# Reordering the projection items at the start of the first GLA pair: value, gate, head 0, the dt/low-rank item, head 1

A Trainium2 kernel in Tile, reviewed for correctness before it was run.

## The reference

~~~python
import math
import jax, jax.numpy as jnp
from jax import lax
import numpy as np
D_MODEL = 1024
BATCH = 1
SEQ = 512
DEPTH = 2
CHUNK = 64
Q_BLOCK = 128
ROPE_THETA = 500000.0
EPS = 1e-6
GLA_HEADS = 4
GLA_KEY_DIM = D_MODEL // 2
GLA_VAL_DIM = D_MODEL
GLA_DK = GLA_KEY_DIM // GLA_HEADS
GLA_DV = GLA_VAL_DIM // GLA_HEADS
GLA_LOW_RANK = 16
GLA_GATE_NORMALIZER = 16.0
SSM_D_INNER = 2 * D_MODEL
SSM_HEAD_DIM = 64
SSM_HEADS = SSM_D_INNER // SSM_HEAD_DIM
SSM_GROUPS = 4
SSM_HEADS_PER_GROUP = SSM_HEADS // SSM_GROUPS
SSM_STATE = 128
SSM_CONV_W = 4
SSM_BC_WIDTH = SSM_GROUPS * SSM_STATE
SSM_CONV_DIM = SSM_D_INNER + 2 * SSM_BC_WIDTH
DIFF_HEADS = 8
DIFF_HEAD_DIM = 64
DIFF_V_DIM = 2 * DIFF_HEAD_DIM
DIFF_QK_WIDTH = DIFF_HEADS * 2 * DIFF_HEAD_DIM
DIFF_V_WIDTH = DIFF_HEADS * DIFF_V_DIM
ROT_DIM = DIFF_HEAD_DIM // 4
DIFF_SUBLN_EPS = 1e-5
N_BRANCHES = 3
D_FF = 4 * D_MODEL
IN_SPLITS = (GLA_KEY_DIM, GLA_KEY_DIM, GLA_VAL_DIM, GLA_LOW_RANK, GLA_VAL_DIM,
             SSM_D_INNER, SSM_CONV_DIM, SSM_HEADS,
             DIFF_QK_WIDTH, DIFF_QK_WIDTH, DIFF_V_WIDTH,
             N_BRANCHES * D_MODEL)
IN_COLS = (GLA_KEY_DIM + GLA_KEY_DIM + GLA_VAL_DIM + GLA_LOW_RANK + GLA_VAL_DIM
           + SSM_D_INNER + SSM_CONV_DIM + SSM_HEADS
           + DIFF_QK_WIDTH + DIFF_QK_WIDTH + DIFF_V_WIDTH + N_BRANCHES * D_MODEL)
kernel_name = 'hybrid_gated_gla_ssd_diffattn_trunk'
F32 = jnp.float32
def _rms(x, eps=EPS):
    xf = x.astype(F32)
    return xf * lax.rsqrt(jnp.mean(xf * xf, axis=-1, keepdims=True) + eps)
def rmsnorm(x, g):
    return (_rms(x) * g.astype(F32)).astype(x.dtype)
def _split_points():
    pts = []
    acc = 0
    for s in IN_SPLITS[:-1]:
        acc += s
        pts.append(acc)
    return pts
def segsum(t):
    T = t.shape[-1]
    tr = jnp.broadcast_to(t[..., :, None], t.shape + (T,))
    strict = jnp.tril(jnp.ones((T, T), bool), -1)
    cs = jnp.cumsum(jnp.where(strict, tr, 0.0), axis=-2)
    return jnp.where(jnp.tril(jnp.ones((T, T), bool)), cs, -jnp.inf)
def gla_mixer(q, k, v, gk_low, g_out, w_gk2, b_gk, norm_g):
    bsz, s_len, _ = q.shape
    nc = s_len // CHUNK
    gk = jax.nn.log_sigmoid(gk_low.astype(F32) @ w_gk2.astype(F32) + b_gk.astype(F32)) / GLA_GATE_NORMALIZER
    def to_chunks(t, d):
        return t.astype(F32).reshape(bsz, nc, CHUNK, GLA_HEADS, d).transpose(1, 0, 3, 2, 4)
    qc = to_chunks(q, GLA_DK) * (GLA_DK ** -0.5)
    kc = to_chunks(k, GLA_DK)
    vc = to_chunks(v, GLA_DV)
    bc = jnp.cumsum(to_chunks(gk, GLA_DK), axis=-2)
    causal = jnp.tril(jnp.ones((CHUNK, CHUNK), bool))
    def step(state, inp):
        qi, ki, vi, bi = inp
        o_inter = jnp.einsum('bhcd,bhde->bhce', qi * jnp.exp(bi), state)
        rel = bi[:, :, :, None, :] - bi[:, :, None, :, :]
        decay = jnp.exp(jnp.where(causal[:, :, None], rel, -jnp.inf))
        scores = jnp.einsum('bhid,bhjd,bhijd->bhij', qi, ki, decay)
        o = o_inter + jnp.einsum('bhij,bhje->bhie', scores, vi)
        b_last = bi[:, :, -1:, :]
        state = state * jnp.exp(b_last)[:, :, 0, :, None] + jnp.einsum(
            'bhcd,bhce->bhde', ki * jnp.exp(b_last - bi), vi)
        return state, o
    s0 = jnp.zeros((bsz, GLA_HEADS, GLA_DK, GLA_DV), F32)
    _, o = lax.scan(step, s0, (qc, kc, vc, bc))
    o = o.transpose(1, 0, 3, 2, 4).reshape(bsz, s_len, GLA_HEADS, GLA_DV)
    g = g_out.astype(F32).reshape(bsz, s_len, GLA_HEADS, GLA_DV)
    o = _rms(o) * norm_g.astype(F32) * jax.nn.silu(g)
    return o.reshape(bsz, s_len, GLA_VAL_DIM).astype(q.dtype)
def ssd_mixer(z, xbc, dt_raw, conv_w, conv_b, dt_bias, a_log, d_skip, norm_g):
    bsz, s_len, _ = z.shape
    nc = s_len // CHUNK
    G, R, P, N = SSM_GROUPS, SSM_HEADS_PER_GROUP, SSM_HEAD_DIM, SSM_STATE
    xp = jnp.pad(xbc.astype(F32), ((0, 0), (SSM_CONV_W - 1, 0), (0, 0)))
    conv = conv_b.astype(F32)
    for i in range(SSM_CONV_W):
        conv = conv + xp[:, i:i + s_len, :] * conv_w[i].astype(F32)
    xbc = jax.nn.silu(conv)
    xs = xbc[..., :SSM_D_INNER]
    bm = xbc[..., SSM_D_INNER:SSM_D_INNER + SSM_BC_WIDTH]
    cm = xbc[..., SSM_D_INNER + SSM_BC_WIDTH:]
    dt = jax.nn.softplus(dt_raw.astype(F32) + dt_bias.astype(F32))
    a = -jnp.exp(a_log.astype(F32))
    x_c = xs.reshape(bsz, nc, CHUNK, G, R, P)
    dtc = dt.reshape(bsz, nc, CHUNK, G, R)
    xdt = x_c * dtc[..., None]
    bc = bm.reshape(bsz, nc, CHUNK, G, N)
    cc = cm.reshape(bsz, nc, CHUNK, G, N)
    da = (dtc * a.reshape(G, R)).transpose(0, 3, 4, 1, 2)
    a_cum = jnp.cumsum(da, axis=-1)
    lmat = jnp.exp(segsum(da))
    y_diag = jnp.einsum('bclgn,bcsgn,bgrcls,bcsgrp->bclgrp', cc, bc, lmat, xdt)
    decay_states = jnp.exp(a_cum[..., -1:] - a_cum)
    states = jnp.einsum('bclgn,bgrcl,bclgrp->bcgrpn', bc, decay_states, xdt)
    states = jnp.concatenate([jnp.zeros_like(states[:, :1]), states], axis=1)
    chunk_decay = jnp.exp(segsum(jnp.pad(a_cum[..., -1], ((0, 0), (0, 0), (0, 0), (1, 0)))))
    states = jnp.einsum('bgrzc,bcgrpn->bzgrpn', chunk_decay, states)[:, :-1]
    y_off = jnp.einsum('bclgn,bcgrpn,bgrcl->bclgrp', cc, states, jnp.exp(a_cum))
    y = y_diag + y_off + x_c * d_skip.astype(F32).reshape(G, R)[:, :, None]
    y = y.reshape(bsz, s_len, SSM_D_INNER) * jax.nn.silu(z.astype(F32))
    y = _rms(y.reshape(bsz, s_len, G, SSM_D_INNER // G)).reshape(bsz, s_len, SSM_D_INNER)
    return (y * norm_g.astype(F32)).astype(z.dtype)
def partial_rope(t, cos, sin):
    half = ROT_DIM // 2
    t1 = t[..., :half]
    t2 = t[..., half:ROT_DIM]
    return jnp.concatenate([t1 * cos - t2 * sin, t2 * cos + t1 * sin, t[..., ROT_DIM:]], axis=-1)
def diff_mixer(q, k, v, positions, lq1, lk1, lq2, lk2, norm_g, lambda_init):
    bsz, s_len, _ = q.shape
    nb = s_len // Q_BLOCK
    q = q.astype(F32).reshape(bsz, s_len, DIFF_HEADS, 2, DIFF_HEAD_DIM)
    k = k.astype(F32).reshape(bsz, s_len, DIFF_HEADS, 2, DIFF_HEAD_DIM)
    v = v.astype(F32).reshape(bsz, s_len, DIFF_HEADS, DIFF_V_DIM)
    inv_freq = ROPE_THETA ** (-jnp.arange(0, ROT_DIM, 2, dtype=F32) / ROT_DIM)
    ang = positions.astype(F32)[..., None] * inv_freq
    cos = jnp.cos(ang)[:, :, None, None, :]
    sin = jnp.sin(ang)[:, :, None, None, :]
    q = partial_rope(q, cos, sin)
    k = partial_rope(k, cos, sin)
    lam = (jnp.exp(jnp.sum(lq1.astype(F32) * lk1.astype(F32)))
           - jnp.exp(jnp.sum(lq2.astype(F32) * lk2.astype(F32))) + lambda_init)
    qb = q.reshape(bsz, nb, Q_BLOCK, DIFF_HEADS, 2, DIFF_HEAD_DIM).transpose(1, 0, 3, 4, 2, 5)
    kt = k.transpose(0, 2, 3, 1, 4)
    vt = v.transpose(0, 2, 1, 3)
    key_chunk = jnp.arange(s_len) // CHUNK
    scale = DIFF_HEAD_DIM ** -0.5
    def attend(args):
        q_blk, blk = args
        q_chunk = (blk * Q_BLOCK + jnp.arange(Q_BLOCK)) // CHUNK
        allowed = key_chunk[None, :] <= q_chunk[:, None]
        s = jnp.einsum('bhtqd,bhtkd->bhtqk', q_blk, kt) * scale
        p = jax.nn.softmax(jnp.where(allowed, s, -jnp.inf), axis=-1)
        w = p[:, :, 0] - lam * p[:, :, 1]
        return jnp.einsum('bhqk,bhkd->bhqd', w, vt)
    o = lax.map(attend, (qb, jnp.arange(nb)))
    o = o.transpose(1, 0, 3, 2, 4).reshape(bsz, s_len, DIFF_HEADS, DIFF_V_DIM)
    o = _rms(o, DIFF_SUBLN_EPS) * norm_g.astype(F32) * (1.0 - lambda_init)
    return o.reshape(bsz, s_len, DIFF_V_WIDTH).astype(positions.dtype if False else jnp.result_type(norm_g))
def setup_inputs(seed: int = 0) -> dict:
    key = jax.random.key(seed)
    ks = jax.random.split(key, 32)
    def nrm(k, shape, scale):
        return jax.random.normal(k, shape, F32) * scale
    x = jax.random.normal(ks[0], (BATCH, SEQ, D_MODEL), F32)
    offset = jax.random.randint(ks[1], (BATCH,), 0, 4096, dtype=jnp.int32)
    positions = offset[:, None] + jnp.arange(SEQ, dtype=jnp.int32)[None, :]
    dt = jnp.exp(jax.random.uniform(ks[10], (DEPTH, SSM_HEADS), F32, math.log(1e-3), math.log(1e-1)))
    return {
        'x': x,
        'positions': positions,
        'norm_mix_g': 1.0 + nrm(ks[2], (DEPTH, D_MODEL), 0.01),
        'w_in': nrm(ks[3], (DEPTH, D_MODEL, IN_COLS), D_MODEL ** -0.5),
        'b_gate': nrm(ks[4], (DEPTH, N_BRANCHES * D_MODEL), 0.01),
        'gla_w_gk2': nrm(ks[5], (DEPTH, GLA_LOW_RANK, GLA_KEY_DIM), GLA_LOW_RANK ** -0.5),
        'gla_b_gk': nrm(ks[6], (DEPTH, GLA_KEY_DIM), 0.01),
        'gla_norm_g': 1.0 + nrm(ks[7], (DEPTH, GLA_DV), 0.01),
        'ssm_conv_w': nrm(ks[8], (DEPTH, SSM_CONV_W, SSM_CONV_DIM), SSM_CONV_W ** -0.5),
        'ssm_conv_b': nrm(ks[9], (DEPTH, SSM_CONV_DIM), 0.01),
        'ssm_dt_bias': dt + jnp.log(-jnp.expm1(-dt)),
        'ssm_a_log': jnp.log(jax.random.uniform(ks[11], (DEPTH, SSM_HEADS), F32, 1.0, 16.0)),
        'ssm_d': 1.0 + nrm(ks[12], (DEPTH, SSM_HEADS), 0.01),
        'ssm_norm_g': 1.0 + nrm(ks[13], (DEPTH, SSM_D_INNER), 0.01),
        'diff_lq1': nrm(ks[14], (DEPTH, DIFF_HEAD_DIM), 0.1),
        'diff_lk1': nrm(ks[15], (DEPTH, DIFF_HEAD_DIM), 0.1),
        'diff_lq2': nrm(ks[16], (DEPTH, DIFF_HEAD_DIM), 0.1),
        'diff_lk2': nrm(ks[17], (DEPTH, DIFF_HEAD_DIM), 0.1),
        'diff_norm_g': 1.0 + nrm(ks[18], (DEPTH, DIFF_V_DIM), 0.01),
        'w_br_gla': nrm(ks[19], (DEPTH, GLA_VAL_DIM, D_MODEL), GLA_VAL_DIM ** -0.5),
        'w_br_ssm': nrm(ks[20], (DEPTH, SSM_D_INNER, D_MODEL), SSM_D_INNER ** -0.5),
        'w_br_diff': nrm(ks[21], (DEPTH, DIFF_V_WIDTH, D_MODEL), DIFF_V_WIDTH ** -0.5),
        'w_out': nrm(ks[22], (DEPTH, D_MODEL, D_MODEL), D_MODEL ** -0.5),
        'norm_mlp_g': 1.0 + nrm(ks[23], (DEPTH, D_MODEL), 0.01),
        'w_mlp_up': nrm(ks[24], (DEPTH, D_MODEL, D_FF), D_MODEL ** -0.5),
        'w_mlp_down': nrm(ks[25], (DEPTH, D_FF, D_MODEL), D_FF ** -0.5),
        'norm_final_g': 1.0 + nrm(ks[26], (D_MODEL,), 0.01),
    }
def reference(x, positions, norm_mix_g, w_in, b_gate, gla_w_gk2, gla_b_gk, gla_norm_g,
              ssm_conv_w, ssm_conv_b, ssm_dt_bias, ssm_a_log, ssm_d, ssm_norm_g,
              diff_lq1, diff_lk1, diff_lq2, diff_lk2, diff_norm_g,
              w_br_gla, w_br_ssm, w_br_diff, w_out, norm_mlp_g, w_mlp_up, w_mlp_down,
              norm_final_g):
    bsz, s_len, _ = x.shape
    pts = _split_points()
    for l in range(DEPTH):
        h = rmsnorm(x, norm_mix_g[l])
        proj = h @ w_in[l]
        (a_q, a_k, a_v, a_gk, a_g, b_z, b_xbc, b_dt,
         c_q, c_k, c_v, gate_logits) = jnp.split(proj, pts, axis=-1)
        y_gla = gla_mixer(a_q, a_k, a_v, a_gk, a_g, gla_w_gk2[l], gla_b_gk[l], gla_norm_g[l])
        y_ssm = ssd_mixer(b_z, b_xbc, b_dt, ssm_conv_w[l], ssm_conv_b[l], ssm_dt_bias[l],
                          ssm_a_log[l], ssm_d[l], ssm_norm_g[l])
        lambda_init = 0.8 - 0.6 * math.exp(-0.3 * l)
        y_diff = diff_mixer(c_q, c_k, c_v, positions, diff_lq1[l], diff_lk1[l], diff_lq2[l],
                            diff_lk2[l], diff_norm_g[l], lambda_init)
        gates = jax.nn.sigmoid((gate_logits + b_gate[l]).astype(F32))
        gates = gates.reshape(bsz, s_len, N_BRANCHES, D_MODEL).astype(x.dtype)
        mixed = (gates[:, :, 0] * (y_gla @ w_br_gla[l])
                 + gates[:, :, 1] * (y_ssm @ w_br_ssm[l])
                 + gates[:, :, 2] * (y_diff.astype(x.dtype) @ w_br_diff[l]))
        x = x + mixed @ w_out[l]
        h = rmsnorm(x, norm_mlp_g[l])
        x = x + jnp.square(jax.nn.relu(h @ w_mlp_up[l])) @ w_mlp_down[l]
    return rmsnorm(x, norm_final_g)
_first_inputs = setup_inputs
def setup_inputs(seed=0):
    import zlib
    import numpy as np
    out = dict(_first_inputs(seed))
    spreads = {}
    factors = {'norm_mix_g': 3.727,
     'b_gate': 8.0,
     'gla_b_gk': 8.0,
     'gla_norm_g': 30.759,
     'ssm_conv_b': 30.304,
     'ssm_d': 64.0,
     'ssm_norm_g': 64.0,
     'diff_norm_g': 64.0,
     'norm_mlp_g': 17.586,
     'norm_final_g': 31.711,
     'diff_lk1': 3.432}
    for name, (base, spread) in spreads.items():
        noise = np.random.default_rng([zlib.crc32(name.encode()), seed]).standard_normal(out[name].shape)
        drawn = base * np.exp(spread * noise) if base else spread * noise
        out[name] = __import__('jax').numpy.asarray(drawn.astype(out[name].dtype))
    for name, factor in factors.items():
        out[name] = (out[name] * factor).astype(out[name].dtype)
    return out
_narrow_inputs = setup_inputs
def setup_inputs(seed=0):
    out = dict(_narrow_inputs(seed))
    wider = {'gla_b_gk': 3.24,
     'gla_norm_g': 6.53,
     'ssm_d': 12.0,
     'ssm_norm_g': 8.48,
     'diff_norm_g': 10.18,
     'norm_mlp_g': 4.09,
     'norm_final_g': 6.37}
    for name, times in wider.items():
        mean = out[name].mean()
        out[name] = (mean + times * (out[name] - mean)).astype(out[name].dtype)
    return out
_drawn_inputs = setup_inputs
def setup_inputs(seed=0):
    import zlib
    import numpy as np
    out = dict(_drawn_inputs(seed))
    spreads = {}
    factors = {}
    for name, (base, spread) in spreads.items():
        noise = np.random.default_rng([zlib.crc32(name.encode()), seed]).standard_normal(out[name].shape)
        drawn = base * np.exp(spread * noise) if base else spread * noise
        out[name] = __import__('jax').numpy.asarray(drawn.astype(out[name].dtype))
    for name, factor in factors.items():
        out[name] = (out[name] * factor).astype(out[name].dtype)
    return out
~~~

## The kernel before

This version passed the check below.

Parts that the change does not touch are left out, as marked.

~~~python
import heapq
import math
from bisect import insort
from contextlib import ExitStack
import numpy as np
import concourse.bass as bass
import concourse.tile as tile
from concourse import mybir
from concourse.masks import make_identity
F32 = mybir.dt.float32
F32R = mybir.dt.float32r
I32 = mybir.dt.int32
U8 = mybir.dt.uint8
AF = mybir.ActivationFunctionType
ALU = mybir.AluOpType
AX = mybir.AxisListType
PSUM = bass.MemoryType.PSUM
DRAM = bass.MemoryType.DRAM
P = 128
S = 512
D = 1024
NT = S // P
KT = D // P
DEPTH = 2
D_FF = 4096
EPS = 1e-6
SUB_EPS = 1e-5
THETA = 500000.0
O_Q, O_K, O_V, O_GK, O_G = 0, 512, 1024, 2048, 2064
O_Z, O_X, O_B, O_C, O_DT = 3088, 5136, 7184, 7696, 8208
O_CQ, O_CK, O_CV, O_GATE = 8240, 9264, 10288, 11312
C_CONVW, C_CONVB = 0, 96
PATTERN = ["x0 z0 x1 z1 b g c z2 x2 z3 x3 g"] * 4
DIFF = ['ggggvkqkqkqkq', 'vkqkqkqkq']
C_MIX, C_MLP, C_BG, C_GK, C_DN, C_SN = 120, 128, 136, 160, 164, 165
N_COLS = 181
NEG = -1.0e30
# ... lines 38 to 49 left out
HOP = 0.22
SLACK, LAG, BACK, AHEAD = 0.4, 0.15, 6.0, 28
POOL_MARGIN = 0.5
QN = 6
FETCH = 4.5
WAKE = 14
DBANKS, MBANKS = 6, 5
LEAD = 2
LAT = {"V": 0.13, "A": 0.1, "G": 0.05}
# ... lines 59 to 74 left out
class Model:
# ... lines 76 to 162 left out
    def probe(self, lanes, t, c):
        while True:
            t0 = t
            for e in lanes:
# ... lines 167 to 204 left out
class Ring:
    def __init__(self, model, pool, bufs):
        self.model, self.pool, self.bufs = model, pool, bufs
    def tile(self, shape, dt, name, bufs=None):
        bufs = bufs or self.bufs
        t = self.pool.tile(shape, dt, name=name, bufs=bufs)
# ... lines 211 to 230 left out
class Flow:
# ... lines 232 to 250 left out
    def take(self, tag, shape, dt=F32):
        home = self.home[tag]
        assert all(self.spare(t) for t in self.limits[tag]), tag
        b = Buf(self, tag, self.pool[tag].tile(shape, dt, name=home, bufs=self.cap[home]))
# ... lines 255 to 269 left out
    def ok(self, w, at):
        if w is None:
            return True
        if isinstance(w, (int, float)):
            return w <= at
# ... lines 275 to 351 left out
    def dense(self):
# ... lines 353 to 377 left out
        except StopIteration:
            self.cur = self.hold = None
            w.free()
            if i == len(it.blocks) - 1:
                it.fin(it)
        return True
    def run(self):
        while True:
            self.model.flush(self.clock - BACK)
            for task in self.tasks:
# ... lines 388 to 467 left out
class Stacked(Weight):
    COLS = 112
# ... lines 470 to 482 left out
class Normed(Acts):
# ... lines 484 to 526 left out
    def use(self, r4):
        k, f = self.k, self.k.f
        nc = k.nc
        if self.apply:
            self.r4, self.r4h = [k.lp.tile([P, NT], F32, name=n) for n in ("r4", "r4h")]
# ... lines 532 to 574 left out
class Trunk:
# ... lines 576 to 594 left out
    def pool(self, name, bufs, **kw):
        return self.ctx.enter_context(self.tc.tile_pool(name=name, bufs=bufs, **kw))
    def act(self, out, in_, func, **kw):
        return self.nc.scalar.activation(out, in_, func, **kw)
    def ring(self, pool, shape, dt, name, bufs=2):
        t = pool.tile(shape, dt, name=name, bufs=bufs)
# ... lines 601 to 606 left out
    def setup(self):
        nc, a, tc = self.nc, self.a, self.tc
        c = self.const
        self.ident = c.tile([P, P], F32, name="ident")
        make_identity(self.tc.nc, self.ident)
        self.ones = c.tile([P, P], F32R, name="one_row")
        self.one_row = self.ones.bitcast(F32)
        nc.gpsimd.memset(self.one_row, 1.0)
        self.xt_dram = [self.dram.tile([KT, P, S], F32, name=f"xt{l}") for l in range(DEPTH)]
        self.gate_dram = [self.dram.tile([3 * KT, P, S], F32, name=f"gates{l}") for l in range(DEPTH)]
        self.low_dram = [self.dram.tile([16, S], F32, name=f"low{l}") for l in range(DEPTH)]
        self.rope_dram = self.dram.tile([2, P, S], F32, name="rope")
        self.ac_dram = [self.dram.tile([32, S], F32, name=f"acs{l}") for l in range(DEPTH)]
        self.cols = [c.tile([P, N_COLS], F32, name=f"cols{l}") for l in range(DEPTH)]
        self.fcol = c.tile([P, KT], F32, name="fcol")
        self.masks = c.tile([P, 5, 16], U8, name="masks")
        self.ident32 = c.tile([P, 32], F32, name="ident32")
    def load_cols(self, l, sp):
        nc, a = self.nc, self.a
        ra, rb, rm = [sp.tile([P, P], F32, name=f"{n}{l}") for n in ("ra", "rb", "rm")]
# ... lines 627 to 648 left out
    def make_masks(self, when):
# ... lines 650 to 655 left out
        for i, b in enumerate((16, 8, 4, 2, 1)):
            n = 64 // b
            mt = sp.tile([P, 64], F32, name=f"mt{i % 2}")
# ... lines 659 to 668 left out
    def more_cols(self, l, when):
# ... lines 670 to 674 left out
        rf = sp.tile([P, P], F32, name="rf")
# ... lines 676 to 686 left out
    def rope_tables(self, when):
# ... lines 688 to 690 left out
        pi = sp.tile([NT, P], I32, name="pi")
        nc.scalar.dma_start(pi, self.a["positions"].rearrange("o (t p) -> (o t) p", p=P))
        pf = sp.tile([NT, P], F32, name="pf")
# ... lines 694 to 698 left out
        ang = sp.tile([P, NT, 8], F32, name="ang")
# ... lines 700 to 703 left out
        a1 = sp.tile([P, NT, 8], F32, name="a1")
        nc.vector.tensor_copy(a1.bitcast(F32R), ang)
        a2 = sp.tile([P, NT, 8], F32, name="a2")
# ... lines 707 to 716 left out
        turn = sp.tile([P, NT, 8], F32, name="turn")
        pr = sp.tile([P, NT, 8], F32, name="pr")
        rn = sp.tile([P, NT, 8], F32, name="rn")
        def frac(dst, src):
            nc.vector.tensor_scalar(rn, src, big, None, op0=ALU.add)
            nc.vector.tensor_scalar(rn, rn, big, None, op0=ALU.subtract)
            nc.vector.tensor_tensor(dst, src, rn, op=ALU.subtract)
        first = True
        for j, ch in enumerate(chunks):
            yield self.f.at(a2, turn) if j else self.f.at(a2)
# ... lines 727 to 738 left out
        for shift in (0.25, 0.0):
            yield self.f.at(turn)
            u = sp.tile([P, NT, 8], F32, name="u")
# ... lines 742 to 747 left out
            trig.append(sp.tile([P, NT, 8], F32, name=f"trig{len(trig)}"))
# ... lines 749 to 775 left out
    def mm3(self, out, x, y, stop):
        self.f.mm(out, x[0], y[0], True, False)
        self.f.mm(out, x[0], y[1], False, False)
        self.f.mm(out, x[1], y[0], False, stop)
# ... lines 780 to 790 left out
    def item_a(self, srcs, acts, fin, extra=(), cond=(), cols=P, chain=False, stacked=False):
# ... lines 792 to 796 left out
        if isinstance(acts, Normed) and acts.early > 0:
            acts.early -= 1
            fin = acts.late(fin, cols, len(extra) + 1)
            extra.append(("tt", ([P, S],)))
            acts, chain = acts.xg, True
        def body(it, i, w):
            ps = it.held[0].ap
# ... lines 804 to 837 left out
    def item_pair(self, srcs, acts, fin):
# ... lines 839 to 859 left out
        order = [lambda b=b, h=h: part(b, h) for _ in range(2) for b in range(2) for h in range(2)]
        return self.item(order, [("d", ([P, 512],))] * 4, body, lambda it: None, acts, (), True)
    def item_w(self, w, c0, acts, fin, extra=(), cond=(), chain=False):
        f = self.f
# ... lines 864 to 897 left out
    def rsqrt_small(self, pool, ss, n, mean, eps, post=1.0):
        V = self.nc.vector
        v = pool.tile([P, n], F32, name="rs_v", bufs=2)
        y = pool.tile([P, n], F32, name="rs_y", bufs=6)
        t = pool.tile([P, n], F32, name="rs_t", bufs=2)
# ... lines 903 to 931 left out
    def diagonal(self, r4):
        hi, lo = [self.sm.tile([P, NT], F32R, name=n, bufs=2) for n in ("r_hi", "r_lo")]
# ... lines 934 to 949 left out
    def dt_task(self, l, ps, ev):
        nc, a, f = self.nc, self.a, self.f
        sp, lp = self.sm, self.lp
        V = nc.vector
        dtb = sp.tile([32, 1], F32, name="dtb", bufs=1)
        nc.sync.dma_start(dtb, a["ssm_dt_bias"][l].rearrange("(h o) -> h o", o=1))
        alog = sp.tile([32, 1], F32, name="alog", bufs=1)
        nc.sync.dma_start(alog, a["ssm_a_log"][l].rearrange("(h o) -> h o", o=1))
        aneg = sp.tile([32, 1], F32, name="aneg", bufs=1)
# ... lines 959 to 992 left out
        self.dtn = lp.tile([P, NT, 32], F32, name="dtn")
        self.acn = lp.tile([P, NT, 32], F32, name="acn")
        self.dec = lp.tile([P, NT - 1, 32], F32, name="dec")
        self.eal = lp.tile([P, NT - 2, 32], F32, name="eal")
# ... lines 997 to 1001 left out
        plv = pl.ap[:, :NT * 32].rearrange("p (t h) -> p t h", t=NT)
        f.mm(plv, self.ident[:, P - 1:P].broadcast_to([P, P]), self.acn, True, True)
        self.act(self.eal, plv[:, 1:NT - 1], AF.Exp)
        V.tensor_tensor(self.dec, plv[:, :NT - 1], self.acn[:, :NT - 1], op=ALU.subtract)
        self.act(self.dec, self.dec, AF.Exp)
        pl.free()
        self.dcols = lp.tile([P, 16], F32, name="dcols")
        drow = sp.tile([P, 32], F32, name="drow", bufs=1)
# ... lines 1010 to 1027 left out
    def ssd_group(self, l, g, h, evdt, quads, evy, before, gates, parts):
        nc, a, f = self.nc, self.a, self.f
        w = a["w_in"][l]
        V, G = nc.vector, nc.gpsimd
# ... lines 1032 to 1076 left out
        def prep():
            yield ([st["evb"], st["evc"]] + ([before["evt"]] if before else []), {"m": 1, "tt": 4})
            bt, ct = st["b"].ap, st["c"].ap
            cp = self.psm()
            for c in range(NT):
                cs = slice(c * P, (c + 1) * P)
                f.mm(cp.ap[:, cs], bt[:, cs], ct[:, cs], True, True)
            cb = self.T("tt", (P, NT, P))
            self.act(cb.ap, cp.ap.rearrange("p (t c) -> p t c", c=P), AF.Copy)
            cp.free()
            G.affine_select(out=cb.ap, in_=cb.ap, pattern=[[0, NT], [1, P]], compare_op=ALU.is_ge,
                            fill=0.0, base=0, channel_multiplier=-1)
            st["cb"] = cb
            st["evcb"].t = f.at(cb.ap)
            yield {"m": 1, "tt": 3}
            bp = self.psm()
            for c in range(NT - 1):
                cs = slice(c * P, (c + 1) * P)
                f.tr(bp.ap[:, cs], bt[:, cs], self.ident)
            bn = [self.T("tt", (P, NT - 1, P), F32R) for _ in range(2)]
            self.split(bn[0].ap, bn[1].ap, bp.ap[:, :(NT - 1) * P].rearrange("p (t c) -> p t c", c=P))
            bp.free()
            st["b"].free()
            st["bn"] = bn
            st["evbn"].t = f.at(*[x.ap for x in bn])
        f.spawn(prep())
        bc = lambda v, c: v[:, c, hs].unsqueeze(2).broadcast_to([P, 8, 64])
        h8 = lambda v: v.rearrange("p (h d) -> p h d", d=64)
        def state():
            for c in range(NT - 1):
                yield ([st["evxd"][c], st["evbn"]] + ([st["evs"][c - 1]] if c else []), {"m": 1, "tt": 2})
                sps = self.psm()
                self.mm3(sps.ap, [x.ap[:, c] for x in st["bn"]], [x.ap for x in st["xd"][c]], True)
                for x in st["xd"][c]:
                    x.free()
                s = self.T("tt", (P, 512))
                if c == 0:
                    self.act(s.ap, sps.ap, AF.Copy)
                else:
                    G.tensor_tensor(h8(s.ap), h8(st["s"][c - 1].ap), bc(self.eal, c - 1), op=ALU.mult)
                    V.tensor_tensor(s.ap, s.ap, sps.ap, op=ALU.add)
                sps.free()
                if c:
                    st["s"][c - 1].free()
                if c < NT - 2:
                    s.users = 2
                st["s"][c] = s
                st["evs"][c].t = f.at(s.ap)
            for x in st["bn"]:
                x.free()
        f.spawn(state())
        def chunk(c):
            cs = slice(c * P, (c + 1) * P)
            yield ([evdt, st["evcb"]], {"tw": 1})
            wt = self.T("tw", (P, 8, P))
            wa = wt.ap
            nc.sync.dma_start(wa, self.ac_dram[l][hs, cs].partition_broadcast(P))
            while st["pace"] > f.clock:
                yield st["pace"]
            st["pace"] = f.clock + 6.0
            for i in range(8):
                if i and i % 4 == 0:
                    yield f.clock + 1.0
                self.act(wa[:, i], wa[:, i], AF.Abs, scale=-1.0, bias=self.acn[:, c, g * 8 + i:g * 8 + i + 1])
            self.act(wa, wa, AF.Exp, scale=-1.0)
            for i in (0, 4):
                G.tensor_tensor(wa[:, i:i + 4], wa[:, i:i + 4],
                                st["cb"].ap[:, c].unsqueeze(1).broadcast_to([P, 4, P]), op=ALU.mult)
            t_wt = f.at(wa)
            yield (st["evx"], st["evbn"], {"m": 1, "tt": 2 + 2 * (c < NT - 1) + (c > 0)})
            xp = self.psm()
            for m in range(4):
                f.tr(xp.ap[:, m * P:(m + 1) * P], st["xs"][m].ap[:, cs], self.ident)
            xdt = self.T("tt", (P, 512))
            V.tensor_tensor(h8(xdt.ap), h8(xp.ap), bc(self.dtn, c), op=ALU.mult)
            xp.free()
            if c < NT - 1:
                xd = self.ring(self.mx, [P, S], F32, "cth")
                G.tensor_tensor(h8(xd), h8(xdt.ap), bc(self.dec, c), op=ALU.mult)
                st["xd"][c] = [self.T("tt", (P, S), F32R) for _ in range(2)]
                hi, lo = [x.ap for x in st["xd"][c]]
                self.act(hi, xd, AF.Copy)
                self.tt(lo, xd, hi.bitcast(F32), ALU.subtract)
                st["evxd"][c].t = f.at(hi, lo)
            if c > 0:
                yt = self.T("tt", (P, 4, P))
                pairs = self.ac_dram[l][hs, cs].rearrange("(j i) c -> i j c", i=2)
                for i in range(2):
                    nc.sync.dma_start(yt.ap[i * 64:i * 64 + 64], pairs[i].partition_broadcast(64))
                self.act(yt.ap, yt.ap, AF.Exp)
            if c == NT - 2:
                st["evt"].t = f.clock
            yield (t_wt, f.at(xdt.ap), {"m": 1})
            yd = self.psm()
            for i in range(8):
                f.mm(yd.ap[i % 2 * 64:i % 2 * 64 + 64, i // 2 * P:i // 2 * P + P], xdt.ap[:, i * 64:i * 64 + 64],
                     wa[:, i], True, True)
            wt.free()
            xdt.free()
            xs = [x.ap[:, cs] for x in st["xs"]]
            for m in range(4):
                V.scalar_tensor_tensor(xs[m], xs[m], self.dcols[:, g * 4 + m:g * 4 + m + 1],
                                       yd.ap[:, m * P:(m + 1) * P], op0=ALU.mult, op1=ALU.add)
            yd.free()
            if c > 0:
                yield (st["evs"][c - 1], {"m": 1})
                yo = self.psm()
                for m in range(4):
                    f.mm(yo.ap[:, m * P:(m + 1) * P], st["s"][c - 1].ap[:, m * P:(m + 1) * P], st["c"].ap[:, cs],
                         True, True)
                st["s"][c - 1].free()
                V.tensor_tensor(yt.ap, yt.ap, yo.ap.rearrange("p (j c) -> p j c", c=P), op=ALU.mult)
                yo.free()
                for m in range(4):
                    G.tensor_tensor(xs[m], xs[m], yt.ap[:, m], op=ALU.add)
                yt.free()
            if c == NT - 1:
                st["c"].free()
                st["cb"].free()
            st["evd"][c].t = f.clock
        def finish():
            yield (st["evd"], st["evz"], {"tt": 3})
            acc = self.T("tt")
            for m in range(4):
                x, z = st["xs"][m].ap, st["z"][m // 2]
                self.tt(x, x, z.ap[:, m % 2], ALU.mult)
                if m % 2:
                    z.free()
                sq = acc.ap if m == 0 else self.ring(self.mx, [P, S], F32, "cth")
                self.act(sq, x, AF.Square)
                if m:
                    self.tt(acc.ap, acc.ap, sq, ALU.add)
            yield (f.at(acc.ap), {"m": 1, "tt": 2})
            db = self.diagonal(self.rstd_of([acc.ap], 0.25 / 512, 0.5))
            acc.free()
            yield (f.at(*[d.ap for d in db]), {"m": 1, "tt": 1})
            r = self.spread(db)
            yield (f.at(r.ap), {"hl": 2})
            hl = self.quad(), self.quad()
            quads.append(hl)
            for m in range(4):
                x = st["xs"][m]
                gc = self.cols[l][:, C_SN + g * 4 + m:C_SN + g * 4 + m + 1]
                hi, lo = hl[0].ap[:, m], hl[1].ap[:, m]
                V.scalar_tensor_tensor(x.ap, x.ap, gc, r.ap, op0=ALU.mult, op1=ALU.mult)
                self.act(hi, x.ap, AF.Copy)
                self.tt(lo, x.ap, hi.bitcast(F32), ALU.subtract)
                x.free()
            r.free()
            evy.t = f.at(hl[0].ap, hl[1].ap)
        f.spawn(finish())
        for c in range(NT):
            f.spawn(chunk(c))
        return st
    def gla_duo(self, l, duo, h, slot, evy, between=lambda: None, before=()):
        nc, a, f = self.nc, self.a, self.f
        w = a["w_in"][l]
        V, G = nc.vector, nc.gpsimd
        first = duo == 0
        shared = {"evv": Event(), "evg": Event(), "first": first}
        def vg_item(c0, gate):
            key = "g" if gate else "v"
            def fin(it, t, ps):
                if first:
                    f.spawn(scaled(it, t, ps))
                else:
                    store(it, t, ps)
            def scaled(it, t, ps):
                yield h.evr4
                store(it, t, ps)
            def store(it, t, ps):
                x = it.held[t // 2].ap[:, t % 2]
                if gate:
                    self.act(x, ps.ap, AF.Tanh, scale=h.r4h[:, t:t + 1] if first else 0.5)
                    V.scalar_tensor_tensor(x, x, 1.0, ps.ap, op0=ALU.add, op1=ALU.mult)
                    x2 = x.rearrange("p (h c) -> p h c", c=256)
                    G.tensor_tensor(x2, x2, self.gnr.unsqueeze(1).broadcast_to([P, 2, 256]), op=ALU.mult)
                elif first:
                    r = h.r4[:, t:t + 1]
                    self.act(x, ps.ap, AF.Copy, scale=r)
                    V.scalar_tensor_tensor(it.held[2 + t // 2].ap[:, t % 2], ps.ap, r, x.bitcast(F32),
                                           op0=ALU.mult, op1=ALU.subtract)
                else:
                    self.split(x, it.held[2 + t // 2].ap[:, t % 2], ps.ap)
                ps.free()
                if t == NT - 1:
                    for i, b in enumerate(it.held):
                        b.users = 4 if gate else 6 if i % 2 else 8
                    shared[key] = it.held
                    shared["ev" + key].t = f.at(*[b.ap for b in it.held])
            self.item_w(w, c0, h.xg if first else h, fin, extra=[("z4", ([P, 2, S],))] * 2 if gate else
                        [("z4", ([P, 2, S], F32R))] * 4, chain=first and not gate)
        def heads(*hds):
            for hd in hds:
                self.gla_head(l, hd, h, shared, slot, evy[hd], before)
        if first:
            vg_item(O_V, False)
            between()
            vg_item(O_G, True)
            heads(0, 1)
        else:
            heads(2)
            vg_item(O_V + 512, False)
            heads(3)
            vg_item(O_G + 512, True)
    def gla_head(self, l, hd, h, shared, slot, evy, before):
        nc, a, f = self.nc, self.a, self.f
        w = a["w_in"][l]
        V, G = nc.vector, nc.gpsimd
        cols = self.cols[l]
        st = {"evq": Event(), "evk": Event(), "evv": shared["evv"], "evg": shared["evg"], "evb": Event(),
              "evkn": Event(), "evqe": Event(), "evsc": Event(), "evs": [Event() for _ in range(3)], "s": [None] * 3}
        pj = [("pj", ([P, S],))]
        hc = slice(hd % 2 * 256, hd % 2 * 256 + 256)
        v_of = lambda c: [shared["v"][i + c // 2].ap[:, c % 2, hc] for i in (0, 2)]
        def v_done(c):
            for i in (0, 2):
                shared["v"][i + c // 2].free()
        def qk_item(c0, key, ev, scale):
            def fin(it):
                self.act(it.held[1].ap, it.held[0].ap, AF.Copy, scale=scale)
                it.held[0].free()
                st[key] = it.held[1]
                ev.t = f.at(it.held[1].ap)
            self.item_a([w[:, c0:c0 + P]], h, fin, extra=pj)
        qk_item(O_K + hd * P, "k", st["evk"], 1.0)
        qk_item(O_Q + hd * P, "q", st["evq"], P ** -0.5)
        def gates():
            yield (st["evk"], before, {"tt": 6, "g1": 1})
            t, e = [self.T("tt") for _ in range(2)]
            nc.sync.dma_start(e.ap, self.low_dram[l].unsqueeze(0).broadcast_to([8, 16, S]))
            nc.sync.dma_start(t.ap[:, :P], a["gla_w_gk2"][l][:, hd * P:(hd + 1) * P].unsqueeze(0).broadcast_to([8, 16, P]))
            low, gw = self.T("tt", (P, S), F32R), self.T("g1", (P, 256), F32R)
            self.act(gw.ap[:, :P], t.ap[:, :P], AF.Copy)
            self.act(low.ap, e.ap, AF.Copy)
            self.sub(gw.ap[64:, :P], t.ap[64:, :P], gw.ap[64:, :P])
            for rows in (slice(32, 64), slice(96, P)):
                self.sub(low.ap[rows], e.ap[rows], low.ap[rows])
            yield (f.at(gw.ap, low.ap), {"m": 1})
            gp = self.psm()
            f.mm(gp.ap, gw.ap[:, :P], low.ap, True, True)
            low.free()
            gw.free()
            b = self.T("tt")
            V.tensor_scalar(t.ap, gp.ap, 0.5, cols[:, C_GK + hd:C_GK + hd + 1], op0=ALU.mult, op1=ALU.add)
            gp.free()
            self.act(e.ap, t.ap, AF.Abs)
            self.act(e.ap, e.ap, AF.Exp, scale=-1.0)
            self.act(e.ap, e.ap, AF.Ln, bias=self.one_row[:, :1])
            V.scalar_tensor_tensor(t.ap, t.ap, 0.0, e.ap, op0=ALU.min, op1=ALU.subtract)
            for c in range(NT):
                cs = slice(c * P, (c + 1) * P)
                V.tensor_tensor_scan(b.ap[:, cs], self.one_row, t.ap[:, cs], 0.0, op0=ALU.mult, op1=ALU.add)
            t.free()
            e.free()
            st["b"] = b
            elast = self.sm.tile([P, NT, 1], F32, name="elast", bufs=2)
            self.act(elast, b.ap.rearrange("p (t c) -> p t c", c=P)[:, :, P - 1:P], AF.Exp, scale=1.0 / 16)
            st["elast"] = elast
            st["evb"].t = f.at(b.ap)
        f.spawn(gates())
        def keys():
            yield ([st["evk"], st["evb"]], {"tt": 3})
            b4 = st["b"].ap.rearrange("p (t c) -> p t c", c=P)
            ke = self.T("tt")
            G.tensor_tensor(ke.ap.rearrange("p (t c) -> p t c", c=P), b4,
                            b4[:, :, P - 1:P].broadcast_to([P, NT, P]), op=ALU.subtract)
            self.act(ke.ap, ke.ap, AF.Exp, scale=-1.0 / 16)
            self.tt(ke.ap, ke.ap, st["k"].ap, ALU.mult)
            yield (f.at(ke.ap), {"m": 1, "tt": 3})
            kp = self.psm()
            for c in range(NT - 1):
                cs = slice(c * P, (c + 1) * P)
                f.tr(kp.ap[:, cs], ke.ap[:, cs], self.ident)
            ke.free()
            kn = [self.T("tt", (P, NT - 1, P), F32R) for _ in range(2)]
            self.split(kn[0].ap, kn[1].ap, kp.ap[:, :(NT - 1) * P].rearrange("p (t c) -> p t c", c=P))
            kp.free()
            t = f.at(*[x.ap for x in kn])
            for c in range(NT - 1):
                yield (t, [st["evv"]], {"m": 1, "g1": 1})
                sps = self.psm()
                self.mm3(sps.ap[:, :256], [x.ap[:, c] for x in kn], v_of(c), True)
                v_done(c)
                s = self.T("g1", (P, 256))
                if c == 0:
                    self.act(s.ap, sps.ap[:, :256], AF.Copy)
                else:
                    V.scalar_tensor_tensor(s.ap, st["s"][c - 1].ap, st["elast"][:, c], sps.ap[:, :256],
                                           op0=ALU.mult, op1=ALU.add)
                sps.free()
                if c:
                    st["s"][c - 1].free()
                if c < NT - 2:
                    s.users = 2
                st["s"][c] = s
                st["evs"][c].t = f.at(s.ap)
            for x in kn:
                x.free()
        f.spawn(keys())
        def scores():
            yield ([st["evq"], st["evk"]], before, {"m": 1, "tt": 4})
            dg = self.psm()
            quarter = [slice(j * 32, j * 32 + 32) for j in range(4)]
            near = lambda ps: ps.ap[:, :P].rearrange("p (t c) -> p t c", c=32)
            def blocks(ps, x, y):
                for c in range(NT):
                    for j, rows in enumerate(quarter):
                        cs = slice(c * P + j * 32, c * P + j * 32 + 32)
                        f.mm(ps.ap[rows, c * 32:c * 32 + 32], x[:, cs], y[:, cs], True, True)
            blocks(dg, st["k"].ap, st["q"].ap)
            sc = self.T("tt", (P, NT, P))
            G.memset(sc.ap, 0.0)
            sd = self.sm.tile([P, NT, 32], F32, name="sd", bufs=2)
            V.tensor_tensor(sd, near(dg), self.ident32.unsqueeze(1).broadcast_to([P, NT, 32]), op=ALU.mult)
            dg.free()
            st["sc"] = sc
            yield (st["evb"], {"tt": 3})
            b, kt, qt = st["b"].ap, st["k"].ap, st["q"].ap
            levels = (64, 32, 16, 8, 4, 2, 1)
            xs, when = {}, {}
            def prep(i):
                bl = levels[i]
                n = S // (2 * bl)
                v3 = lambda ap: ap.rearrange("p (n b) -> p n b", b=2 * bl)
                x = self.T("tt")
                x3, b3 = v3(x.ap), v3(b)
                G.tensor_tensor(x3, b3, b3[:, :, bl - 1:bl].broadcast_to([P, n, 2 * bl]), op=ALU.subtract)
                self.act(x3[:, :, 0:bl], x3[:, :, 0:bl], AF.Exp, scale=-1.0 / 16)
                self.act(x3[:, :, bl:], x3[:, :, bl:], AF.Exp, scale=1.0 / 16)
                self.tt(x3[:, :, 0:bl], x3[:, :, 0:bl], v3(kt)[:, :, 0:bl], ALU.mult)
                self.tt(x3[:, :, bl:], x3[:, :, bl:], v3(qt)[:, :, bl:], ALU.mult)
                xs[i] = x
                when[i] = f.at(x.ap)
            prep(0)
            for i, bl in enumerate(levels):
                if i < 6:
                    yield {"tt": 1}
                    prep(i + 1)
                else:
                    yield {"tt": 1}
                    qe = self.T("tt")
                    self.act(qe.ap, b, AF.Exp, scale=1.0 / 16)
                    self.tt(qe.ap, qe.ap, qt, ALU.mult)
                    st["qe"] = qe
                    st["evqe"].t = f.at(qe.ap)
                yield (when[i], {"m": 1})
                lp = self.psm()
                x = xs.pop(i)
                if i == 0:
                    for c in range(NT):
                        xc = x.ap[:, c * P:(c + 1) * P]
                        f.mm(lp.ap[:64, c * 64:c * 64 + 64], xc[:, :64], xc[:, 64:], True, True)
                    x.free()
                    self.act(sc.ap[:64, :, 64:], lp.ap[:64, :256].rearrange("p (t c) -> p t c", c=64), AF.Copy)
                elif i == 1:
                    for c in range(NT):
                        for j in (0, 2):
                            xc = x.ap[:, c * P + j * 32:c * P + j * 32 + 64]
                            f.mm(lp.ap[quarter[j], c * 32:c * 32 + 32], xc[:, :32], xc[:, 32:], True, True)
                    x.free()
                    for j in (0, 2):
                        self.act(sc.ap[quarter[j], :, quarter[j + 1]], near(lp)[quarter[j]], AF.Copy)
                else:
                    blocks(lp, x.ap, x.ap)
                    x.free()
                    dst, src = [v.rearrange("p t (n b) -> p t n b", b=2 * bl)[:, :, :, bl:] for v in (sd, near(lp))]
                    m = self.masks[:, i - 2].rearrange("p (n b) -> p n b", b=bl)
                    V.copy_predicated(dst, m.unsqueeze(1).broadcast_to(list(src.shape)), src)
                lp.free()
            for j, rows in enumerate(quarter):
                if j % 2:
                    self.act(sc.ap[rows, :, rows], sd[rows], AF.Copy)
                else:
                    V.tensor_copy(sc.ap[rows, :, rows], sd[rows])
            st["q"].free()
            st["k"].free()
            st["b"].free()
            yield {"tt": 2}
            parts = [self.T("tt", (P, NT, P), F32R) for _ in range(2)]
            self.act(parts[0].ap, sc.ap, AF.Copy)
            self.tt(parts[1].ap, sc.ap, parts[0].ap.bitcast(F32), ALU.subtract)
            sc.free()
            t = f.at(*[x.ap for x in parts])
            ss = self.sm.tile([P, NT], F32, name="ss", bufs=2)
            ops = []
            for c in range(NT):
                yield (t, [st["evv"], st["evg"], st["evqe"]] + ([st["evs"][c - 1]] if c else []), {"m": 1 - c % 2})
                cs = slice(c * P, (c + 1) * P)
                if c % 2 == 0:
                    ops.append(self.psm())
                o = ops[-1].ap[:, c % 2 * 256:c % 2 * 256 + 256]
                self.mm3(o, [x.ap[:, c] for x in parts], v_of(c), c == 0)
                v_done(c)
                if c > 0:
                    f.mm(o, qe.ap[:, cs], st["s"][c - 1].ap, False, True)
                    st["s"][c - 1].free()
                if c % 2:
# ... lines 1475 to 1515 left out
    def diff_lambda(self, l):
# ... lines 1517 to 1519 left out
        s2 = sp.tile([P, 2], F32, name="lam_s", bufs=1)
# ... lines 1521 to 1527 left out
        nlam = lp.tile([P, 1], F32, name="nlam")
# ... lines 1529 to 1531 left out
        self.dcol = lp.tile([P, 1], F32, name="dcol")
        nc.vector.tensor_scalar(self.dcol, self.cols[l][:, C_DN:C_DN + 1], 1.0 - li, None, op0=ALU.mult)
    def diff_duo(self, l, duo, h, slot, evy, whole, table, gates):
        nc, a, f = self.nc, self.a, self.f
        w = a["w_in"][l]
        V, G = nc.vector, nc.gpsimd
# ... lines 1538 to 1550 left out
        def rope_item(i, hh):
# ... lines 1552 to 1577 left out
            table[0] = it
        heads = [0, 0]
        for c in DIFF[duo]:
            if c == "v":
# ... lines 1582 to 1584 left out
            else:
                i = "qk".index(c)
                rope_item(i, heads[i])
                heads[i] += 1
        v_of = lambda t, hh: nat[t // 2].ap[:, t % 2, hh * P:(hh + 1) * P]
        def head(hh):
# ... lines 1591 to 1599 left out
            rc = self.sm.tile([P, NT, 2], F32, name="rc", bufs=3)
# ... lines 1601 to 1627 left out
            ss = self.sm.tile([P, NT], F32, name="dss", bufs=2)
# ... lines 1629 to 1662 left out
        def step(hh, t, qh, ql, ks, o, rc, ev, pb):
# ... lines 1664 to 1666 left out
            mx = self.sm.tile([P, 2], F32, name="mx")
            sm = self.sm.tile([P, 2], F32, name="smm")
            for s in range(2):
                sps = self.psm()
                cs = slice(t % 2 * P, t % 2 * P + P)
                f.mm(sps.ap[:, :n], qh.ap[:, s, cs], ks[s].ap[:, :n], True, False)
                f.mm(sps.ap[:, :n], ql.ap[:, s, cs], ks[s].ap[:, :n], False, True)
                if s == 1:
                    qh.free()
                    ql.free()
                V.memset(sps.ap[0:64, n - 64:n], NEG)
                V.tensor_reduce(mx[:, s:s + 1], sps.ap[:, :n], axis=AX.X, op=ALU.max, negate=True)
                self.act(pr_t[:, s, :n], sps.ap[:, :n], AF.Exp, bias=mx[:, s:s + 1], accum_out=sm[:, s:s + 1])
                sps.free()
            V.reciprocal(rc[:, t], sm)
            cf = self.sm.tile([P, 1], F32, name="cf")
# ... lines 1683 to 1776 left out
    def layer(self, l, ns, more):
# ... lines 1778 to 1780 left out
        def first():
# ... lines 1782 to 1785 left out
            self.gnr = self.lp.tile([P, 256], F32, name="gnr")
# ... lines 1787 to 1795 left out
        def dt_item():
            self.item_a([w[:, O_DT:O_DT + 32], w[:, O_GK:O_GK + 16]], h,
                        lambda it: f.spawn(self.dt_task(l, it.held[0], evdt)), cols=48, stacked=True)
        self.gla_duo(l, 0, h, gs[0], evg, dt_item)
        st = None
# ... lines 1801 to 1848 left out
        for m in range(KT):
            self.item_a([a["w_out"][l][:, m * P:(m + 1) * P]], ma, out_fin(m), extra=[("res", ([P, S],))],
                        chain=True).hook = reload(m)
        self.mlp(l, n2, xn, more)
    def mlp(self, l, ns, xn, more):
        nc, a, f = self.nc, self.a, self.f
        V = nc.vector
# ... lines 1856 to 1868 left out
        def up(s):
            for j in range(4):
# ... lines 1871 to 1881 left out
                it = self.item_a([a["w_mlp_up"][l][:, c0:c0 + P]], ns.xg, fin,
                                 extra=[("hl", ([P, 4, S], F32R))] * 2 if j == 0 else (),
                                 cond=() if j == 0 else opened[s], chain=True)
                if j == 0:
                    def hook(it, s=s):
# ... lines 1887 to 1889 left out
        def down(s):
# ... lines 1891 to 1900 left out
            for m in range(KT - 2 if split else KT):
                self.item_a([srcs[m]], acts, lambda it, m=m: add(m, it.held[0], slice(0, S)), chain=True)
            if split:
                self.item_pair(srcs[-2:], acts, lambda i, h, ps: add(KT - 2 + i, ps, self.halves[h]))
# ... lines 1905 to 1918 left out
    def load_x(self, ns):
        nc, f = self.nc, self.f
        V = nc.vector
# ... lines 1922 to 1924 left out
        warm = self.sm.tile([P, 1], F32, name="warm", bufs=1)
# ... lines 1926 to 1941 left out
        ss = self.sm.tile([P, 4, NT], F32, name="ssx", bufs=1)
# ... lines 1943 to 2028 left out
def emit(tc, a, out, depth=DEPTH):
    with ExitStack() as ctx:
        ctx.enter_context(tc.manual_schedule(engines={getattr(mybir.EngineType, e) for e in ("PE", "Activation", "DVE", "Pool", "SP")}))
        k = Trunk(tc, ctx, a, out)
        k.setup()
        norms = [Normed(k, k.cols[l][:, C_MIX:C_MIX + 8], 1, True) for l in range(depth)] + [Final(k)]
        k.f.spawn(k.load_x(norms[0]))
        k.f.spawn(k.make_masks(norms[0].evr4))
# ... lines 2037 to 2039 left out
_INS = ["x", "positions", "norm_mix_g", "w_in", "b_gate", "gla_w_gk2", "gla_b_gk", "gla_norm_g",
# ... lines 2041 to 2049 left out
def kernel(**inputs):
# ... lines 2051 to 2055 left out
    for name in _INS:
# ... lines 2057 to 2060 left out
        aps[name] = nc.dram_tensor(f"in_{name}", arr.shape, mybir.dt.from_np(arr.dtype),
                                   kind="ExternalInput").ap()
    out = nc.dram_tensor("out_y", (1, S, D), F32, kind="ExternalOutput").ap()
# ... lines 2064 to 2068 left out
~~~

## The change

The change reorders the dense projection queue at the start of each layer. The output-gate projection now follows the value projection directly, and head 0's key and query projections come next. The small stacked projection for the SSD time steps and the GLA low-rank gate input now sits between head 0 and head 1. The aim is to start head 0's score work earlier and to use the 48-column item as filler while head 0's vector and scalar work runs.

~~~diff
--- before.py
+++ after.py
@@ -1270,11 +1270,12 @@
             for hd in hds:
                 self.gla_head(l, hd, h, shared, slot, evy[hd], before)
         if first:
             vg_item(O_V, False)
+            vg_item(O_G, True)
+            heads(0)
             between()
-            vg_item(O_G, True)
-            heads(0, 1)
+            heads(1)
         else:
             heads(2)
             vg_item(O_V + 512, False)
             heads(3)
~~~

## The check

The check is the build for the chip, then a run in the instruction-level simulator with its race detector on. The run must end, and the outputs must be finite and agree with the reference within bounds. The ways it can end:

A. it passes
B. a data race: two accesses to the same memory (SBUF, PSUM or DRAM) that nothing orders, a PSUM bank conflict among them
C. a semaphore race: a wait that different increments can meet, or an increment or clear that is not ordered with a wait and can change what the wait sees
D. deadlock or hang: instructions wait on each other for ever, whether the build finds the cycle, the simulator stops, or the run times out
E. NaN or inf turns up in an output or on the way
F. wrong values: finite, but they differ from the reference by more than the check allows
G. a read of memory that was never written or still holds another tile's data, or an access out of bounds
H. the build refuses the kernel: no space, an operand or instruction that the hardware rules do not allow, or a check of the builder such as low-precision accumulation
I. the chip stops the program with an error

## The review, before the run

The diff changes only the order in which items are queued. The main question is which consumers relied on the old order instead of on an event.

**What the moved item produces.** `between` is `dt_item`. It projects `w[:, O_DT:O_DT + 32]` and `w[:, O_GK:O_GK + 16]`, and its `fin` spawns `dt_task(l, it.held[0], evdt)`. In the code shown, this is the only use of `O_GK`. So `low_dram[l]`, `ac_dram[l]`, `dtn`, `acn`, `dec` and `eal` can be written only after this item has run.

**SSD consumers.** `chunk` starts with `yield ([evdt, st["evcb"]], {"tw": 1})`, so `ac_dram`, `acn` and `dtn` are guarded by `evdt`. `state` reads `eal` after `evxd`, which comes from `chunk`. These are safe in any order.

**GLA consumer of `low_dram`: the place that deserves the least trust.** `gates()` in `gla_head` begins with `yield (st["evk"], before, {"tt": 6, "g1": 1})`. It then issues `nc.sync.dma_start(e.ap, self.low_dram[l].unsqueeze(0)...)`.
- The call is `self.gla_duo(l, 0, h, gs[0], evg, dt_item)`, so `before` keeps its default `()`.
- Nothing in that wait names `evdt` or any event for the low-rank rows. The only condition besides slots is head 0's own key projection.

Old queue: V, dt, G, K0, Q0, K1, Q1. The dt item preceded `evk` of head 0 by the whole G item plus K0. G is four token tiles of about 24 matmuls of 512 columns, near 20 us at about 0.21 us each. That was ample time for `dt_task` to emit its write.

New queue: V, G, K0, Q0, dt, K1, Q1.
- K0's `fin` sets `evk` shortly after its last matmul; allow one or two microseconds for evacuation and the late scaling.
- Q0 then needs about 24 matmuls, near 5 us, and only after that does dt begin.
- `gates()` of head 0 therefore becomes ready during Q0, before dt's first matmul is emitted.

**Could slots hold `gates()` back?** It needs six `tt` and one `g1`. `scores()` waits for `evq`, `keys()` for `evb`, and V and G hold `z4`. Nothing visible occupies `tt` in bulk at that point, so the task should run at once.

**Does Tile repair it?** The schedule is manual and dependencies follow emission order. A read emitted before the first write has no producer. The later write only becomes a write-after-read, so no semaphore makes the DMA wait. `low_dram` has one tile per layer, so layer 0 has no older contents to read. The load takes a never-written DRAM tile. If the build or simulator let it through, the NaN would pass through `low`, `gp` and `b` into head 0's scores.

**Early normalisation.** `acts.early` is now consumed by K0 instead of dt if, as it appears, the `1` in `Normed(..., 1, True)` is that count. `late(fin, cols, len(extra) + 1)` takes the column count and the held index, so K0 with its `pj` buffer gets index 2. Its `fin` still uses `held[0]` and `held[1]`. The dt item then reads the normalised activations. This looks sound, though `late` is not shown.

**PSUM and `z4`.** V and G keep their buffers and user counts (8/6 and 4). Their banks are released after `h.evr4`, which does not depend on dt. No cycle is visible.

**Head 1 and the second duo.** K1 is queued after dt, so `gates()` of head 1 has about one item of margin. Heads 2 and 3 come later still.

**Races and numerics.** The read and the later write of `low_dram` are still tracked, so the order is wrong but not racy. Arithmetic is otherwise unchanged.

Chances: A 8%, B 2%, C 1%, D 4%, E 13%, F 3%, G 64%, H 4%, I 1%.

Forecast: G.

## The result

The version produced NaN or inf.

~~~text
NonfiniteError: low0_87 has 65536 nan elements, 100%
~~~

## Why

**Where the number comes from.** `self.low_dram` holds one tile per layer, `self.dram.tile([16, S], F32, name=f"low{l}")`, so `low0` is the layer 0 tile. It has 16 × 512 = 8192 elements. The message counts 65536, which is 8 × 16 × 512. That is the shape of the source in `gates()`: `nc.sync.dma_start(e.ap, self.low_dram[l].unsqueeze(0).broadcast_to([8, 16, S]))`. So the check fired on this read of the low-rank gate rows, and every element read was NaN. The simulator fills memory that was never written with NaN, and `low0` is a single tile with no earlier user.

**Why nothing had been written.** Apart from its definition, `O_GK` occurs, in the lines shown, only in `dt_item`, which is passed to `gla_duo` as `between`. Its `fin` spawns `dt_task`. The store into `low_dram` is in lines left out, but by the lines shown its data comes from that item.

The reader waits on `yield (st["evk"], before, {"tt": 6, "g1": 1})`. The call `self.gla_duo(l, 0, h, gs[0], evg, dt_item)` leaves `before` at `()`. So the wait covers the head's own key projection and free slots, and nothing that stands for the low-rank rows.

The old queue was V, dt, G, K0, Q0, K1, Q1. The dt item stood ahead of the whole G item and K0, and by the code shown that distance alone put the store before the read. The new queue is V, G, K0, Q0, dt, K1, Q1. Head 0's `evk` can now be set while Q0 is still running, before the dt item starts. `gates()` of head 0 then emits its load first. Tile derives dependencies from the order in which instructions are issued, so a load issued before the store has no producer to wait for.

**Repair.** None is shown. The smallest one the evidence supports is to put `between()` back directly after `vg_item(O_V, False)`. The rest of the change may then keep `heads(0)` and `heads(1)` as separate calls, since `heads(0, 1)` only loops over them. That restores the queue of the version that passed; the edited form is not run. It restores the distance in the queue but adds no event.

A sturdier repair keeps the new queue and makes `gates()` of both heads wait on an event that `dt_task` sets after it has issued the store to `low_dram[l]` (not run). Reusing `evdt` through `before` would also hold back `scores()`. Whether `evdt` is set after that store is in lines left out.

**The G item.** `vg_item(O_G, True)` stood ahead of the heads before the change and still does. What matters is that `between()` now follows `heads(0)`. Whether moving G ahead of `between()` alone would have left enough distance was not run.

**Not settled.** The message names neither the head nor the instruction. All four heads issue the same broadcast in layer 0; that it was head 0 is inferred from the queue order. The run does not show whether head 1 would have had enough margin. A store that itself wrote NaN is not excluded by the message alone, but a store of the plain tile would count 8192 elements.

## On a chip

It would do harm. By the code, nothing makes head 0's load wait for the store, and the Trainium skill's page "DMA: Bandwidth & Descriptors" says a dependent DMA is ordered only by waiting on the earlier one's completion semaphore. The load would fetch whatever the DRAM held, and head 0's gate decays would be computed from that; what it would hold on a first run is not stated by anything shown.

## The review in hindsight

The review named the cause: `gates()` reads `low_dram` while its wait carries no event for the dt item, and that item now comes after Q0. The step that found it was listing every consumer of `dt_item`'s results and asking which one waits on an event.

It chose G where the outcome was E. Its sentence "If the build or simulator let it through, the NaN would pass through `low`, `gp` and `b`" names the NaN outcome. The slip is in the weights, 64% for G against 13% for E, which took it as likelier that a read of never-written DRAM is reported as such. It had already noted that "`low_dram` has one tile per layer, so layer 0 has no older contents to read". That rules out a read of another tile's bytes and leaves a load of a fresh float32 DRAM tile, which in this simulator shows up as NaN, so a non-finite value was the first thing to be seen.

Its timings in microseconds were estimates from matmul counts. The queue order and the wait list show the hazard without them.

## What to carry to other kernels

When queued work is reordered, list each result of the moved item and find the wait of every consumer. A consumer whose wait names no event for that result, directly or through a task it waits on, may have been ordered by queue distance alone, and the move can take that away. Data passed through a DRAM tile needs this check too, because a load issued before the store has no producer to wait for. In this simulator such a load of a fresh float32 DRAM tile shows up as NaN, and an element count that matches a broadcast view points to the reading instruction.
